# A change to a kernel

A Trainium2 kernel in Tile. Each change is traced through the code before it is run; then its result is given, and at the end why.

## The inputs

From the reference program:

~~~python
D_MODEL = 1024
BATCH = 1
SEQ = 256
DEPTH = 2
CTX_LEN = 256
GRID_W = 64
Q_BLOCK = 128
ROPE_THETA = 10000.0
NORM_EPS = 1e-6
HY_WIDTH = D_MODEL // 4
HY_SHORT = 3
HY_EMB = 33
HY_FILTER_HIDDEN = 64
HY_FAST_DECAY = 0.3
HY_SLOW_DECAY = 1.5
HY_DECAY_TARGET = 1e-2
DIFF_HEADS = 4
DIFF_WIDTH = D_MODEL // 4
DIFF_V_DIM = DIFF_WIDTH // DIFF_HEADS
DIFF_QK_DIM = DIFF_V_DIM // 2
GQA_HEAD_DIM = 64
GQA_WIDTH = D_MODEL // 2
GQA_HEADS = GQA_WIDTH // GQA_HEAD_DIM
GQA_KV_HEADS = GQA_HEADS // 4
GQA_REP = GQA_HEADS // GQA_KV_HEADS
MIX_WIDTH = HY_WIDTH + DIFF_WIDTH + GQA_WIDTH
OFF_DQ = 3 * HY_WIDTH
OFF_DK = OFF_DQ + 2 * DIFF_HEADS * DIFF_QK_DIM
OFF_DV = OFF_DK + 2 * DIFF_HEADS * DIFF_QK_DIM
OFF_GQ = OFF_DV + DIFF_WIDTH
OFF_GK = OFF_GQ + GQA_WIDTH
OFF_GV = OFF_GK + GQA_KV_HEADS * GQA_HEAD_DIM
IN_COLS = OFF_GV + GQA_KV_HEADS * GQA_HEAD_DIM
IN_SPLITS = [OFF_DQ, OFF_DK, OFF_DV, OFF_GQ, OFF_GK, OFF_GV]
D_FF = 256 * math.ceil(8 * D_MODEL / 3 / 256)
~~~

The reference program's inputs, by name, type and shape:

~~~text
x: float32 [1, 256, 1024]
c: float32 [1, 1024]
ctx: float32 [1, 256, 1024]
c_ctx: float32 [1024]
w_ada: float32 [2, 1024, 6144]
b_ada: float32 [2, 6144]
g_mix: float32 [2, 1024]
g_ffn: float32 [2, 1024]
w_in: float32 [2, 1024, 2304]
w_out: float32 [2, 1024, 1024]
hy_conv_w: float32 [2, 3, 768]
hy_conv_b: float32 [2, 768]
hy_w1: float32 [2, 33, 64]
hy_b1: float32 [2, 64]
hy_w2: float32 [2, 64, 64]
hy_b2: float32 [2, 64]
hy_w3: float32 [2, 64, 512]
hy_freq: float32 [2, 64]
hy_skip: float32 [2, 256]
diff_lq1: float32 [2, 32]
diff_lk1: float32 [2, 32]
diff_lq2: float32 [2, 32]
diff_lk2: float32 [2, 32]
diff_subln: float32 [2, 64]
gqa_qnorm: float32 [2, 64]
gqa_knorm: float32 [2, 64]
ffn_wg: float32 [1, 1024, 2816]
ffn_wu: float32 [1, 1024, 2816]
ffn_wd: float32 [1, 2816, 1024]
moe_router: float32 [1, 1024, 8]
moe_wg: float32 [1, 8, 1024, 3584]
moe_wu: float32 [1, 8, 1024, 3584]
moe_wd: float32 [1, 8, 3584, 1024]
g_final: float32 [1024]
~~~

## The kernel

This version passes the check below. Parts that the changes do not touch are left out, as marked.

~~~python
import math
from contextlib import ExitStack
import numpy as np
import concourse.bass as bass
import concourse.tile as tile
from concourse import mybir
from concourse._compat import with_exitstack
F32 = mybir.dt.float32
F32R = mybir.dt.float32r
I32 = mybir.dt.int32
AF = mybir.ActivationFunctionType
OP = mybir.AluOpType
AX = mybir.AxisListType
PSUM = bass.MemoryType.PSUM
D = 1024
KC = D // 128
SEQ = 256
DEPTH = 2
HY = 256
DFF = 2816
NE = 8
DFFE = 3584
EPS = 1e-6
DH, DQK, DV = 4, 32, 64
GH, GKV, GD = 8, 2, 64
OFF_DQ, OFF_DK, OFF_DV, OFF_GQ, OFF_GK = 768, 1024, 1280, 1536, 2048
R_CW, R_CB, R_SKIP, R_SUB, R_B1, R_B2, R_FREQ, R_GM, R_GF, R_BA = 0, 18, 24, 26, 27, 28, 29, 30, 38, 46
R_ALL = 94
MAGIC = 12582912.0
TWO_PI_HI = 6.28125
TWO_PI_MID = float(np.float32(2 * math.pi - 6.28125))
TWO_PI_LO = float(np.float32(2 * math.pi - 6.28125 - np.float64(np.float32(2 * math.pi - 6.28125))))
PI_SAFE = 3.1415925
CAPS = [192, 160, 96, 96, 64, 64, 64, 32]
COLS = [(0, 0, 0, "B"), (128, 1, 0, "B"), (256, 0, 128, "A"), (320, 4, 0, "A"), (384, 5, 0, "A"), (448, 6, 0, "A"),
        (512, 1, 128, "C"), (544, 2, 0, "C"), (576, 2, 32, "C"), (608, 2, 64, "C"), (640, 3, 0, "C"), (672, 3, 32, "C"),
        (704, 3, 64, "C"), (736, 7, 0, "C")]
WIDE = {"B": 128, "A": 64, "C": 32}
RAW = 16
UPS = [(0, 1024), (1024, 1024), (2048, 1024), (3072, 512)]
@with_exitstack
def trunk(ctx: ExitStack, tc: tile.TileContext, I, out, dbg=None):
    nc = tc.nc
    V, S, G, PE = nc.vector, nc.scalar, nc.gpsimd, nc.tensor
    def show(name, ap):
        if dbg is not None and name in dbg:
            nc.sync.dma_start(dbg[name], ap)
    def show4(name, aps):
        if dbg is not None and name in dbg:
            for t, ap in enumerate(aps):
                nc.sync.dma_start(dbg[name][:, t], ap)
    dr = ctx.enter_context(tc.tile_pool(name="spill", bufs=1, space=bass.MemoryType.DRAM))
    kq = ctx.enter_context(tc.tile_pool(name="keep", bufs=1))
    pa = ExitStack()
    kp = pa.enter_context(tc.tile_pool(name="consts", bufs=1))
    psum = pa.enter_context(tc.tile_pool(name="psum", bufs=2, space=PSUM))
    def bank(group, dt=F32):
        return psum.tile([128, 512], dt, name="ps" + group, tag=group, bufs=4 if group == "a" else 2)
    def run(g):
        for _ in g:
            pass
    def merge(*streams):
        done = [0] * len(streams)
        while True:
            left = [(done[j] / n, j) for j, (_, n) in enumerate(streams) if done[j] < n]
            if not left:
                break
            j = min(left)[1]
            next(streams[j][0], None)
            done[j] += 1
        for g, _ in streams:
            run(g)
    def chain(*gens):
        for g in gens:
            yield from g
    def fr(ap):
        return ap.bitcast(F32)
    rows = kp.tile([128, 2, 128], F32, name="rows")
    S.dma_start(rows, I["p_rows"].rearrange("l r c -> r l c"))
    kc1 = kp.tile([128, 386], F32, name="kc1")
    S.dma_start(kc1, I["k_one"])
    sel = kc1[:, 128:386]
    ident = kq.tile([128, 128], F32, name="ident")
    V.tensor_copy(ident, kc1[:, 0:128])
    identr = kq.tile([128, 128], F32R, name="identr")
    V.tensor_copy(identr, kc1[:, 0:128])
    nhalf = kq.tile([128, 16], F32, name="nhalf")
    V.memset(nhalf, -0.5)
    cst = kp.tile([128, KC, 32], F32, name="cst")
    V.memset(cst, 0.0)
    rT, gn, lam = [], [], []
    for i in range(DEPTH):
        rT.append(kp.tile([128, 128], F32, name=f"rT{i}"))
# ... lines 94 to 98 left out
    vecs = kp.tile([128, 2, 256], F32, name="vecs")
    rope = kp.tile([128, 2, 192], F32, name="rope")
    def head_params():
        nc.sync.dma_start(vecs, I["p_vecs"].rearrange("(o l) c -> o l c", o=1).to_broadcast([128, 2, 256]))
        nc.sync.dma_start(rope, I["k_rope"].rearrange("(t p) c -> p t c", p=128))
        for i in range(DEPTH):
            V.tensor_scalar(vecs[:, i, 0:64], vecs[:, i, 0:64], -GD ** -0.5, None, op0=OP.mult)
            gn.append(vecs[:, i, 0:128].rearrange("p (a d) -> p a d", a=2))
            lam.append(kp.tile([128, 1], F32, name=f"lam{i}"))
            ls = kp.tile([128, 2], F32, name="ls", bufs=2)
# ... lines 109 to 114 left out
    C4 = [kp.tile([128, 2, 2, 256], F32R, name=f"c4{j}") for j in range(2)]
    Hf = [None, None]
    def filters():
        with tc.tile_pool(name="flt", bufs=1) as fp:
            feat = fp.tile([33, 256], F32, name="feat")
            nc.sync.dma_start(feat, I["k_feat"])
            w1 = fp.tile([33, 2, 64], F32, name="w1")
            nc.sync.dma_start(w1, I["hy_w1"].rearrange("l k n -> k l n"))
            w2 = fp.tile([128, 128], F32, name="w2")
            V.memset(w2, 0.0)
            w3 = fp.tile([128, 512], F32, name="w3")
# ... lines 126 to 129 left out
            dec = fp.tile([128, 2, 512], F32, name="dec")
            nc.sync.dma_start(dec, I["k_dec"].rearrange("(t p) c -> p t c", p=128))
            dft = []
            for j in range(4):
                raw = wk.tile([128, 2, 256], F32, name="dftraw", tag="t2k", bufs=4)
                nc.sync.dma_start(raw, I["k_dft"][j].rearrange("(t p) k -> p t k", p=128))
                t = C4[j] if j < 2 else fp.tile([128, 2, 2, 256], F32R, name=f"dft{j}")
# ... lines 137 to 141 left out
            for w, r in ((w1.rearrange("k l n -> k (l n)"), R_B1), (w2, R_B2)):
                ps = bank("s")
                PE.matmul(ps[:, 0:256], w, a, start=True, stop=True)
                y = fp.tile([128, 256], F32, name="y", tag="hh")
                k = fp.tile([128, 256], F32, name="k", tag="hl")
# ... lines 147 to 150 left out
                for cc in (TWO_PI_HI, TWO_PI_MID, TWO_PI_LO):
                    V.scalar_tensor_tensor(y, k, -cc, y, op0=OP.mult, op1=OP.add)
                V.tensor_scalar(y, y, PI_SAFE, -PI_SAFE, op0=OP.min, op1=OP.max)
                a = fp.tile([128, 256], F32, name="a")
                S.activation(a, y, AF.Sin)
                yield
            for i in range(DEPTH):
                o = slice(64 * i, 64 * i + 64)
                hd = []
                for t in range(2):
                    ps = bank("s")
                    PE.matmul(ps, a[o, 128 * t:128 * t + 128], w3[o], start=True, stop=True)
                    hd.append(fp.tile([128, 512], F32, name="hd", tag="hd", bufs=2))
                    V.tensor_mul(hd[t], ps, dec[:, t])
                    yield
                Hf[i] = dr.tile([128, 2, 2, 256], F32, name=f"hf{i}")
                for j in range(2):
                    hs = fp.tile([128, 2, 256], F32, name="hs", tag="hs", bufs=2)
# ... lines 169 to 173 left out
                    hh = fp.tile([128, 2, 256], F32R, name="hh", tag="hh")
                    hl = fp.tile([128, 2, 256], F32R, name="hl", tag="hl")
# ... lines 176 to 178 left out
                    hf = fp.tile([128, 2, 256], F32, name="hf", tag="hs", bufs=2)
# ... lines 180 to 189 left out
    wp = pa.enter_context(tc.tile_pool(name="w", bufs=2))
    wk = pa.enter_context(tc.tile_pool(name="wk", bufs=2))
    up = pa.enter_context(tc.tile_pool(name="up", bufs=1))
    def wraw(src, a, b, pool=None, bufs=3):
        raw = (pool or wp).tile([128, a, b], F32, name="raw", tag="raw", bufs=bufs)
        nc.sync.dma_start(raw, src)
        return raw
    def wload(src, a, b, raw=None):
        raw = wraw(src, a, b) if raw is None else raw
        hi = wp.tile([128, a, b], F32R, name="whi", tag="whi")
        lo = wp.tile([128, a, b], F32R, name="wlo", tag="wlo")
        S.activation(hi, raw, AF.Copy)
        V.tensor_sub(lo, raw, fr(hi))
        return hi, lo
    def rows_k(w, c0, n, k0=0, k1=KC):
        return w[128 * k0:128 * k1, c0:c0 + n].rearrange("(k p) n -> p k n", p=128)
    def mm3(ps, l, r, first, last):
        PE.matmul(ps, l[0], r[0], start=first, stop=False)
        PE.matmul(ps, l[0], r[1], start=False, stop=False)
        PE.matmul(ps, l[1], r[0], start=False, stop=last)
    held, ada_tag = {}, ["t"]
    def ada_part(i, v, *pool, hbs=(0, 1)):
        if (i, v) not in held:
            held[i, v] = wk.tile([128, D], F32, name="adp", tag="adp", bufs=2)
# ... lines 214 to 225 left out
    def ada_cols(i, v, r=None, *pool, hbs=(0, 1)):
        yield from ada_part(i, v, *pool, hbs=hbs)
        adp = held.pop((i, v)) if 1 in hbs else held[i, v]
        ps = bank("t")
        k0, k1 = 4 * hbs[0], 4 * hbs[-1] + 4
        for k in range(k0, k1):
            PE.matmul(ps[:, 2 * k:2 * k + 2], adp[:, 128 * k:128 * k + 128], sel[:, 0:2], start=True, stop=True)
        if 0 in hbs:
            cols[i, v] = kp.tile([128, KC, 2], F32, name=f"col{i}{v}")
# ... lines 235 to 243 left out
    def ada_rows(i, v, dst):
        adp = held.pop((i, v))
        S.dma_start(adp[2:3], I["b_ada"][i:i + 1, D * v:D * v + D])
        for hb in range(2):
            sl = slice(512 * hb, 512 * hb + 512)
            for s, d in enumerate(dst):
                ps = bank("t")
                PE.matmul(ps, sel[:, 2 + 128 * s:130 + 128 * s], adp[:, sl], start=True, stop=True)
                S.activation(d[:, sl], ps, AF.Copy)
    def ada_sum(i, v, n, then, *args):
        acc = [wk.tile([128, D], F32, name="acc", tag="aTl" if s else "aTh") for s in range(n)]
        for k in range(KC):
            for hb in range(2):
                sl = slice(512 * hb, 512 * hb + 512)
                raw = wk.tile([128, 512], F32, name="raw", tag="t2k", bufs=4)
                c0 = D * v + 512 * hb
                nc.sync.dma_start(raw, I["w_ada"][i, 128 * k:128 * k + 128, c0:c0 + 512])
                for s, a in enumerate(acc):
                    c = cst[:, k, s:s + 1]
                    if k == 0:
# ... lines 264 to 269 left out
    def sum_cols(i, v, acc, ones, r=None):
        n = len(acc)
        ps = bank("t")
        for k in range(KC):
# ... lines 274 to 276 left out
        cols[i, v] = kp.tile([128, KC, n], F32, name=f"col{i}{v}")
# ... lines 278 to 283 left out
    def sum_rows(i, v, acc, ones, dst):
        for hb in range(2):
            sl = slice(512 * hb, 512 * hb + 512)
            row = wk.tile([1, 512], F32, name="brow", tag="t2k", bufs=4)
            S.dma_start(row, I["b_ada"][i:i + 1, D * v + 512 * hb:D * v + 512 * hb + 512])
            for a, d in zip(acc, dst):
                V.tensor_add(a[0:1, sl], a[0:1, sl], row)
                ps = bank("t")
                PE.matmul(ps, ones, a[:, sl], start=True, stop=True)
                S.activation(d[:, sl], ps, AF.Copy)
    def load_x(s):
        xs = [wk.tile([128, D], F32, name="xn", tag="aTl" if s else "aTh") for _ in range(2)]
        for t in range(2):
            nc.sync.dma_start(xs[t], I["ctx" if s else "x"][0, 128 * t:128 * t + 128])
        return xs
    def normed(H, s, xs=None):
        ss = wk.tile([128, 2, 2], F32, name="ss", tag="ss", bufs=2)
        rs = wk.tile([128, 2], F32, name="rs", tag="rs", bufs=2)
        if xs is None:
            srcs = H[2 * s:2 * s + 2]
            xs = [wk.tile([128, D], F32, name="xn", tag="aTl" if s else "aTh") for _ in range(2)]
        else:
            srcs = xs
        for hb in range(2):
            for t in range(2):
                sq = wk.tile([128, 512], F32, name="sq", tag="e", bufs=5)
# ... lines 310 to 316 left out
    def turn_x(xs, k2):
        ps = bank("ts"[k2 % 2])
        for kk in range(2):
            for t in range(2):
                k = 2 * k2 + kk
                PE.transpose(ps[:, 256 * kk + 128 * t:256 * kk + 128 * t + 128], xs[t][:, 128 * k:128 * k + 128], ident)
        return ps
    def modulate(s, ps, k2, col_a, col_b, uh, ul):
        tk = slice(256 * s, 256 * s + 256)
        u = wk.tile([128, 2, 256], F32, name="u", tag="t2k", bufs=4)
        for kk in range(2):
            k = 2 * k2 + kk
            S.activation(u[:, kk], ps[:, 256 * kk:256 * kk + 256], AF.Identity, bias=col_b[:, k, s:s + 1],
                         scale=col_a[:, k, s:s + 1])
        V.tensor_copy(uh[:, 2 * k2:2 * k2 + 2, tk], u)
        V.tensor_sub(ul[:, 2 * k2:2 * k2 + 2, tk], u, fr(uh[:, 2 * k2:2 * k2 + 2, tk]))
    def norm_T(col_a, col_b, uh, ul, xss):
        for s, xs in enumerate(xss):
            for k2 in range(KC // 2):
                modulate(s, turn_x(xs, k2), k2, col_a, col_b, uh, ul)
    def xblock(u, w, c0, n, tiles, take, pst=None, done=0):
        uh, ul = u
        kc = 1024 // n
        pst = pst or {}
        for k0 in range(done, KC, kc):
            hi, lo = wload(rows_k(w, c0, n, k0, k0 + kc), kc, n)
            for t, a, b in tiles:
# ... lines 344 to 354 left out
    def rope_apply(src, nm, half, c, s, tag):
        w = 2 * half
        t1 = wk.tile([128, nm, w], F32, name="t1", tag=tag, bufs=2)
        t2 = wk.tile([128, nm, w], F32, name="t2", tag=tag + "b", bufs=1)
        V.tensor_mul(t1, src, c[:, None, :].to_broadcast([128, nm, w]))
        for j in range(2):
            V.tensor_mul(t2[:, :, j * half:(j + 1) * half], src[:, :, (1 - j) * half:(2 - j) * half],
                         s[:, None, j * half:(j + 1) * half].to_broadcast([128, nm, half]))
        V.tensor_add(t1, t1, t2)
        return t1
    evac_n = [0]
    def evac(dst, src):
        evac_n[0] += 1
        if evac_n[0] % 2:
            S.activation(dst, src, AF.Copy)
        else:
            V.tensor_copy(dst, src)
    def softmax_block(ps, n, e, ssum):
        nm = wk.tile([128, 1], F32, name="nm", tag="nm", bufs=4)
        V.tensor_reduce(nm, ps[:, 0:n], axis=AX.X, op=OP.min)
        S.activation(e[:, 0:n], ps[:, 0:n], AF.Exp, bias=nm, scale=-1.0, accum_out=ssum)
    pair = {}
    def half_of(tag):
        if tag in pair:
            return pair.pop(tag)
        t = wk.tile([128, 2, 4, 128], F32, name="two", tag=tag, bufs=2)
        pair[tag] = t[:, 1]
        return t[:, 0]
    def to_keys(a, nk):
        ps = bank("t")
        for c in range(nk):
            PE.transpose(ps[:, 128 * c:128 * c + 128], a[:, 128 * c:128 * c + 128], ident)
        at = half_of("aTh")
        evac(at[:, 0:nk], ps[:, 0:128 * nk].rearrange("p (c q) -> p c q", q=128))
        return at
    blocks = [0]
    def etile():
        blocks[0] += 1
        if blocks[0] % 9 < 5:
            return wk.tile([128, 512], F32, name="e", tag="e", bufs=5)
        return half_of("aTl").rearrange("p c q -> p (c q)")
    def staged(units, lags, *stages):
        for n in range(len(units) + lags[-1]):
            for j, f in reversed(list(zip(lags, stages))):
                if 0 <= n - j < len(units):
                    f(*units[n - j])
            yield
    def keys_of(s):
        return (0, 4) if s == 0 else (2, 2)
    def mixer(i, u, streams, pools, begun, first, extra):
# ... lines 405 to 408 left out
        def take_dqk(t, ps):
# ... lines 410 to 414 left out
            st = wk.tile([128, 16, 3, 32], F32R, name="st", tag="st", bufs=1)
# ... lines 416 to 430 left out
        def take_dv(t, ps):
            evac(dv[:, t], ps[:, 0:256])
        dqk = xblock(u, w, OFF_DQ, 512, [(t, 0 if t < nq else 256, 512) for t in range(4)], take_dqk, begun, 4 if begun else 0)
        ap_ = pools("mix")
        qT = ap_.tile([96, 8, ntok], F32R, name="qT", tag="X1")
        kT = ap_.tile([96, 8, 512], F32R, name="kT", tag="X2")
        dv = ap_.tile([128, 4, 256], F32, name="dv", tag="vh")
# ... lines 438 to 440 left out
        od = ap_l.tile([128, 2 * streams, 256], F32, name="od", tag="od")
        E, SM, AT, PV = {}, {}, {}, {}
        def values(ps, h, at, v, kt0, nk):
            for c in range(nk):
                PE.matmul(ps[:, 64 * h:64 * h + 64], at[:, c], v[:, kt0 + c], start=(c == 0), stop=(c == nk - 1))
        def d_scores(s, qt, h):
            kt0, nk = keys_of(s)
            n, q0 = 128 * nk, 256 * s + 128 * qt
            if h == 0:
                SM[s, qt] = wk.tile([128, 2, DH], F32, name="sm", tag="sm", bufs=2)
# ... lines 451 to 459 left out
        def d_weights(s, qt, h):
            n = 128 * keys_of(s)[1]
            es, sm = E.pop((s, qt, h)), SM[s, qt]
            r = wk.tile([128, 1], F32, name="smr", tag="smr", bufs=2)
            V.reciprocal(r, sm[:, 1, h:h + 1])
            V.scalar_tensor_tensor(r, r, lam[i], sm[:, 0, h:h + 1], op0=OP.mult, op1=OP.mult)
            V.scalar_tensor_tensor(es[0][:, 0:n], es[1][:, 0:n], r, es[0][:, 0:n], op0=OP.mult, op1=OP.add)
            E[s, qt, h] = es[0]
        def d_turn(s, qt, h):
            AT[s, qt, h] = to_keys(E.pop((s, qt, h)), keys_of(s)[1])
        def d_values(s, qt, h):
            if h == 0:
                PV[s, qt] = bank("a")
            ps = PV[s, qt]
            values(ps, h, AT.pop((s, qt, h)), dv[:, :, 64 * h:64 * h + 64], *keys_of(s))
            if h == DH - 1:
                sm = SM[s, qt][:, 0]
                V.reciprocal(sm, sm)
                V.tensor_mul(od[:, 2 * s + qt].rearrange("p (h d) -> p h d", d=DV),
                             ps[:, 0:256].rearrange("p (h d) -> p h d", d=DV),
                             sm[:, :, None].to_broadcast([128, DH, DV]))
        d_units = [(s, qt, h) for s in range(streams) for qt in range(2) for h in range(DH)]
        d_attn = staged(d_units, (0, 1, 2, 3), d_scores, d_weights, d_turn, d_values)
        keys = (ap_l if streams == 2 else hp).tile([128, 2, GKV, 512], F32R, name="keys",
                                                   tag="keys" if streams == 2 else "H1")
        kg, kgl = keys[:, 0], keys[:, 1]
        gv = ap_l.tile([128, 4, GKV * GD], F32, name="gv", tag="gv")
        gt_ = [None, None]
        qg = []
        for j in range(2):
            tab = wk.tile([128, 2, 2, GD], F32, name="tab", tag=f"tab{j}", bufs=1)
# ... lines 491 to 497 left out
        def head_norm(src, nh, t, j):
            sq = wk.tile([128, nh, GD], F32, name="hsq", tag="t2k", bufs=4)
            ss = wk.tile([128, nh], F32, name="hss", tag=f"hss{j}", bufs=2)
            rs = wk.tile([128, nh], F32, name="hrs", tag=f"hrs{j}", bufs=2)
# ... lines 502 to 507 left out
            else:
                r = wk.tile([128, nh, GD], F32, name="r", tag="rp", bufs=2)
# ... lines 510 to 512 left out
        def take_gq(g):
            def take(t, ps):
                r = head_norm(ps[:, 0:256].rearrange("p (h d) -> p h d", d=GD), 4, t, 0)
                st = wk.tile([128, 4, 2, GD], F32R, name="gst", tag="e", bufs=5)
                S.activation(st[:, :, 0], r, AF.Copy)
                V.tensor_sub(st[:, :, 1], r, fr(st[:, :, 0]))
                sf = st.rearrange("p h a d -> p h (a d)")
                ps = bank("t", F32R)
                for m in range(4):
                    PE.transpose(ps[:, 128 * m:128 * m + 128], sf[:, m], identr)
                evac(qg[0][:, 4 * g:4 * g + 4, 128 * t:128 * t + 128], fr(ps).rearrange("p (m q) -> p m q", q=128))
            return take
        def take_gkv(t, ps):
            r = head_norm(ps[:, 0:128].rearrange("p (h d) -> p h d", d=GD), GKV, t, 1)
            st = wk.tile([128, 2, GKV, 2, GD], F32R, name="kst", tag="kst", bufs=2)
# ... lines 528 to 538 left out
        x0 = ap_l.tile([128, 2, ntok], F32, name="x0", tag="x0")
        vv = ap_l.tile([128, 2, ntok], F32, name="vv", tag="vv")
        def short_conv(ct, ps, dst):
            r = rT[i]
            S.activation(dst, ps, AF.Identity, bias=r[:, R_CB + ct:R_CB + ct + 1],
                         scale=r[:, R_CW + 6 + ct:R_CW + 7 + ct])
            d3 = dst.rearrange("p (s t) -> p s t", t=256)
            p3 = ps.rearrange("p (s t) -> p s t", t=256)
            V.scalar_tensor_tensor(d3[:, :, 1:256], p3[:, :, 0:255], r[:, R_CW + ct:R_CW + ct + 1],
                                   d3[:, :, 1:256], op0=OP.mult, op1=OP.add)
            V.scalar_tensor_tensor(d3[:, :, 0:255], p3[:, :, 1:256], r[:, R_CW + 12 + ct:R_CW + 13 + ct],
                                   d3[:, :, 0:255], op0=OP.mult, op1=OP.add)
        def hy_blocks():
            for grp in (2, 1, 0):
# ... lines 553 to 562 left out
                for j in range(2):
# ... lines 564 to 566 left out
                    elif grp == 1:
                        x1 = wk.tile([128, 512], F32, name="x1", tag="t2k", bufs=4)
# ... lines 569 to 577 left out
        qg.append(ap_.tile([128, GH, ntok], F32R, name="qg", tag="X1"))
        for g in range(2):
            run(xblock(u, w, OFF_GQ + 256 * g, 256, [(t, 0, 256) for t in range(nq)], take_gq(g)))
        yh = up.tile([128, KC, ntok], F32R, name="yh", tag="uh")
        yl = up.tile([128, KC, ntok], F32R, name="yl", tag="ul")
        def split_y(c, src):
            S.activation(yh[:, c], src, AF.Copy)
            V.tensor_sub(yl[:, c], src, fr(yh[:, c]))
        def g_scores(s, qt, h):
            kt0, nk = keys_of(s)
            n, q0, g = 128 * nk, 256 * s + 128 * qt, h // 4
            keys = slice(128 * kt0, 128 * kt0 + n)
            if h == 0:
                SM[s, qt] = wk.tile([128, GH], F32, name="sm1", tag="sm", bufs=2)
            ps = bank("s")
            PE.matmul(ps[:, 0:n], qg[0][:, h, q0:q0 + 128], kg[:, g, keys], start=True, stop=False)
            PE.matmul(ps[:, 0:n], qg[0][:, h, q0:q0 + 128], kgl[:, g, keys], start=False, stop=True)
            e = wk.tile([128, 512], F32, name="e", tag="e", bufs=5)
            softmax_block(ps, n, e, SM[s, qt][:, h:h + 1])
            E[s, qt, h] = e
        def g_turn(s, qt, h):
            e, nk = E.pop((s, qt, h)), keys_of(s)[1]
            if h % 4 == 0:
                AT[s, qt, h // 4] = [wk.tile([128, 4, 2, 128], F32, name="two", tag=tag, bufs=2) for tag in ("aTh", "aTl")]
            ps = bank("t")
            for c in range(nk):
                PE.transpose(ps[:, 128 * c:128 * c + 128], e[:, 128 * c:128 * c + 128], ident)
            evac(AT[s, qt, h // 4][h % 2][:, 0:nk, h % 4 // 2], ps[:, 0:128 * nk].rearrange("p (c q) -> p c q", q=128))
        def g_values(s, qt, h):
            if h % 4 < 3:
                return
            if h == 3:
                PV[s, qt] = bank("a")
            g, at = h // 4, AT.pop((s, qt, h // 4))
            kt0, nk = keys_of(s)
            for c in range(nk):
                for p in range(2):
                    PE.matmul(PV[s, qt][64 * p:64 * p + 64, 256 * g:256 * g + 256], gv[:, kt0 + c, GD * g:GD * g + GD],
                              at[p][:, c], start=(c == 0), stop=(c == nk - 1), tile_position=(0, 64 * p),
                              skip_group_check=True)
        def g_finish(s, qt, h):
# ... lines 619 to 622 left out
            rb = wk.tile([128, GH, GD], F32, name="rb", tag="t2k", bufs=4)
# ... lines 624 to 628 left out
            rt = wk.tile([128, 512], F32, name="rt", tag="t2k", bufs=4)
# ... lines 630 to 637 left out
        hfs = ap_.tile([128, 2, 2, 256], F32, name="hfs", tag="vh")
        G.dma_start(hfs, Hf[i])
        def hy_conv():
            vt = [p.tile([128, 2, streams, 256], F32R, name=f"vt{a}", tag=t)
# ... lines 642 to 652 left out
            Y = ap_.tile([128, 2, 2, 2, ntok], F32R, name="Y", tag="X2")
            for kt in range(2):
# ... lines 655 to 664 left out
                for o, (a, b) in enumerate(((hr, hi_), (hi_, hr))):
                    t = [wk.tile([128, streams, 256], F32, name="pt", tag="t2k", bufs=4) for _ in range(2)]
# ... lines 667 to 676 left out
            for ct in range(2):
# ... lines 678 to 684 left out
                yt = wk.tile([128, 512], F32, name="yt", tag="t2k", bufs=4)
# ... lines 686 to 690 left out
        def diff_norm():
            on = wk.tile([128, 4, 256], F32, name="on", tag="st", bufs=1)
            for t in range(nq):
                p3 = od[:, t].rearrange("p (h d) -> p h d", d=64)
                sq = wk.tile([128, DH, 64], F32, name="dsq", tag="t2k", bufs=4)
                ss = wk.tile([128, DH], F32, name="dss", tag="dss", bufs=2)
                rs = wk.tile([128, DH], F32, name="drs", tag="drs", bufs=2)
# ... lines 698 to 704 left out
            for c in range(2):
# ... lines 706 to 708 left out
                yt = wk.tile([128, 512], F32, name="yt", tag="t2k", bufs=4)
# ... lines 710 to 733 left out
    def residual(ps, t, hb, gate, H):
        sl = slice(512 * hb, 512 * hb + 512)
        tmp = wk.tile([128, 512], F32, name="tmp", tag="t2k", bufs=4)
        V.tensor_mul(tmp, ps, gate[:, sl])
        V.tensor_add(H[t][:, sl], H[t][:, sl], tmp)
    def dense_ffn(u, gate, H, ap_):
        FT = DFF // 128
        half = FT // 2
        for fh in range(2):
            hh = ap_.tile([128, half, 512], F32R, name="hh", tag="hh")
            hl = ap_.tile([128, half, 512], F32R, name="hl", tag="hl")
            for f0 in range(0, half, 2):
# ... lines 746 to 759 left out
                for j in range(nf):
                    pg, pu = pst[j]
                    sg = wk.tile([128, 512], F32, name="sg", tag="t2k", bufs=4)
# ... lines 763 to 766 left out
            for hb in range(2):
                pst = [bank(g) for g in "stst"]
                for f0 in range(0, half, 2):
                    nf = min(2, half - f0)
                    r0 = 128 * (fh * half + f0)
                    hi, lo = wload(I["ffn_wd"][0][r0:r0 + 128 * nf, 512 * hb:512 * hb + 512]
# ... lines 773 to 781 left out
    def new_u():
        uh = up.tile([128, KC, 512], F32R, name="uh", tag="uh")
        ul = up.tile([128, KC, 512], F32R, name="ul", tag="ul")
        return uh, ul
    def gates(i, v, n, pool):
        gts = [pool.tile([128, D], F32, name="gt", tag=f"gt{s}") for s in range(n)]
        ada_rows(i, v, gts)
        return gts
    AP = 8
    def begin():
        pst = {t: bank("a") for t in range(4)}
        def products(ts, ws):
            for t in ts:
                tk = slice(128 * t, 128 * t + 128)
                for k in range(4):
                    hi, lo = [x[:, k % 2] for x in ws[k // 2]]
                    mm3(pst[t], (u[0][:, k, tk], u[1][:, k, tk]), (hi, lo), k == 0, False)
        ET = mybir.EngineType
        with tc.tile_pool(name="start", bufs=1) as stp, tc.manual_schedule(
                engines={ET.PE, ET.Activation, ET.DVE, ET.SP}):
            def ada(v, hb):
                run(ada_cols(0, v, R_GM if v else None, stp, 8, hbs=(hb,)))
            def mod(s, ps, k2):
                modulate(s, ps, k2, cols[0, 1], cols[0, 0], *u)
# ... lines 806 to 828 left out
    H = hp = None
    for i in range(DEPTH):
# ... lines 831 to 838 left out
        with ExitStack() as mx:
            def pools(name):
                return mx.enter_context(tc.tile_pool(name=f"{name}{i}", bufs=1))
# ... lines 842 to 844 left out
        if H is None:
            hp = ctx.enter_context(tc.tile_pool(name="res", bufs=1, side="right"))
            H = []
            for j, nm in enumerate(("x", "ctx")):
                h = hp.tile([128, 2, D], F32, name="H", tag=f"H{j}")
                S.dma_start(h, I[nm].rearrange("o (t p) d -> p (o t) d", p=128))
                H += [h[:, 0], h[:, 1]]
        with tc.tile_pool(name=f"prj{i}", bufs=1) as gp:
            gt = [held.pop((i, 2))] if last else gates(i, 2, n, gp)
            run(project(y, I["w_out"][i], 2 * n, gt, H))
        show4(f"h{i}", H)
        if not last:
            u = new_u()
            norm_T(cols[i, 4], cols[i, 3], *u, [normed(H, s) for s in range(2)])
            with tc.tile_pool(name="ffn", bufs=1) as fp:
                gt = [fp.tile([128, D], F32, name="gt", tag=f"gt{s}") for s in range(n)]
                for v in (2, 5):
                    held[i + 1, v] = wk.tile([128, D], F32, name="adp", tag="adp", bufs=2)
                ones = fp.tile([128, 128], F32, name="ones")
# ... lines 864 to 874 left out
    ud = [dr.tile([128, KC, 256], F32, name=f"ud{a}") for a in range(2)]
    hd = dr.tile([128, 2, D], F32, name="hd")
# ... lines 877 to 880 left out
    mr = ctx.enter_context(tc.tile_pool(name="moer", bufs=1, side="right"))
    gtf = mr.tile([128, D], F32, name="gtf")
    with tc.tile_pool(name="route", bufs=1) as rp:
        krow = rp.tile([128, 392], F32, name="krow")
# ... lines 885 to 889 left out
        slot = krow[:, 200:392]
        ones = rp.tile([128, 128], F32, name="ones")
        V.memset(ones, 1.0)
        tri = rp.tile([128, 128], F32, name="tri")
        S.dma_start(tri, I["k_tri"])
        rw = rp.tile([128, KC, NE], F32, name="rw")
        S.dma_start(rw, I["moe_router"][0].rearrange("(k p) e -> p k e", p=128))
        rws = rp.tile([128, KC, 2, NE], F32R, name="rws")
# ... lines 898 to 904 left out
        lt = rp.tile([16, 256], F32, name="lt")
# ... lines 906 to 909 left out
        lp = rp.tile([128, 2, 2, NE], F32, name="lp")
        V.tensor_copy(lp.rearrange("p t a e -> p (t a e)"), ps[:, 0:32])
        lg = rp.tile([128, 2, NE], F32, name="lg")
        V.tensor_add(lg, lp[:, :, 0], lp[:, :, 1])
        S.activation(gtf, held.pop((i, 5)), AF.Copy)
        utok = [mr.tile([128, 2, D], F32R, name="utok", tag="hA", bufs=2), hp.tile([128, 2, D], F32R, name="utok", tag="H1")]
        for a in range(2):
# ... lines 917 to 922 left out
        def place(val, n, name):
# ... lines 924 to 926 left out
            gt1 = rp.tile(sh, F32, name=name + "_gt")
            eq1 = rp.tile(sh, F32, name=name + "_eq")
            pl = rp.tile([128, n, NE], F32, name=name + "_pl")
# ... lines 930 to 935 left out
        mask = rp.tile([128, 2, NE], F32, name="mask")
        V.tensor_scalar(mask, place(lg, 2, "l"), 2.0, None, op0=OP.is_lt)
        lm = rp.tile([128, 2], F32, name="lm")
        V.reduce_max(lm, lg, axis=AX.X)
        ge = rp.tile([128, 2, NE], F32, name="ge")
# ... lines 941 to 943 left out
        gs = rp.tile([128, 2], F32, name="gsum")
        V.reduce_sum(gs, ge, axis=AX.X)
        V.reciprocal(gs, gs)
        gates_e = mr.tile([128, 2, NE], F32, name="gates_e")
# ... lines 948 to 954 left out
        cnt = rp.tile([128, 1, NE], F32, name="cnt")
        V.tensor_copy(cnt[:, 0], pc[:, 0:8])
        pos = rp.tile([128, 2, NE], F32, name="pos")
        V.scalar_tensor_tensor(pos, mask, -1000.0, pc[:, 8:24].rearrange("p (t e) -> p t e", e=8), op0=OP.mult,
                               op1=OP.add)
        perm = rp.tile([128, NE, NE], F32, name="perm")
        V.tensor_tensor(perm, place(cnt, 1, "c")[:, 0, None, :].to_broadcast([128, NE, NE]), rr, op=OP.is_equal)
        def permuted(val, n, dst):
            sh = [128, n, NE, NE]
            tmp = rp.tile(sh, F32, name="ptmp", bufs=2)
            V.tensor_mul(tmp, val[:, :, None, :].to_broadcast(sh), perm[:, None].to_broadcast(sh))
            V.reduce_sum(dst, tmp, axis=AX.X)
        cs = rp.tile([128, 1, NE], F32, name="cs")
        permuted(cnt, 1, cs)
        ov = rp.tile([128, NE], F32, name="ov")
        V.tensor_tensor(ov, cs[:, 0], capr, op=OP.is_gt)
        ctl = rp.tile([128, 9], F32, name="ctl")
        V.reduce_sum(ctl[:, 8:9], ov, axis=AX.X)
        et = rp.tile([128, NE, NE], F32, name="et")
        V.tensor_mul(et, perm, ee)
        V.reduce_sum(ctl[:, 0:8], et, axis=AX.X)
        ctli = mr.tile([128, 9], I32, name="ctli")
        V.tensor_copy(ctli, ctl)
        posr = rp.tile([128, 2, NE], F32, name="posr")
        permuted(pos, 2, posr)
        gates_r = mr.tile([128, 2, NE], F32, name="gates_r")
        permuted(gates_e, 2, gates_r)
        pick = mr.tile([128, 2, 768], F32R, name="pick")
# ... lines 983 to 990 left out
    def ex(r):
        if r not in ids:
            v = nc.values_load(ctli[0:1, r:r + 1], engines=[mybir.EngineType.SP], min_val=0, max_val=NE - 1)
            ids[r] = bass.ds(v, 1)
        return ids[r]
    pm = ctx.enter_context(ExitStack())
    rawp = pm.enter_context(tc.tile_pool(name="raws", bufs=RAW))
    mp = pm.enter_context(tc.tile_pool(name="moe", bufs=1))
    mps = pm.enter_context(tc.tile_pool(name="mps", bufs=4, space=PSUM))
    def mbank(tag, dt=F32):
        return mps.tile([128, 512], dt, name="m" + tag, tag=tag, bufs={"b": 3, "a": 3, "q": 2}[tag])
    def load_raw(src, a, b):
        raw = rawp.tile([128, a, b], F32, name="raw", tag="raw")
        nc.sync.dma_start(raw, src)
        return raw
    newest = [None]
    def split_w(raw, a, b):
        hi = mp.tile([128, a, b], F32R, name="whi", tag="whi", bufs=2)
        lo = mp.tile([128, a, b], F32R, name="wlo", tag="wlo", bufs=2)
        S.activation(hi, raw, AF.Copy)
        newest[0] = V.tensor_sub(lo, raw, fr(hi))
        return hi, lo
    def mload(src, a, b):
        return split_w(load_raw(src, a, b), a, b)
    def wblock(w, e, r0, nr, c0, ncol):
        src = w[0][e, r0:r0 + nr, c0:c0 + ncol]
        return src.rearrange("o (k p) n -> p (o k) n", p=128)
    WG, WU, WD = I["moe_wg"], I["moe_wu"], I["moe_wd"]
    NF = DFFE // 128
    xs, acc = {}, []
    units = {r: [] for r in range(NE)}
    for c0, r, _, kind in COLS:
        u = units[r]
        if kind == "C" and u and u[-1][0] == "C" and len(u[-1]) == 2:
            u[-1] += (c0,)
        else:
# ... lines 1027 to 1029 left out
    def after(n, fn, *args):
        due.setdefault(now[0] + n, []).append((fn, args))
    def drive(rounds):
        flat = [(n, s) for n, rnd in enumerate(rounds) for s in rnd]
        raws, tiles, ahead = {}, {}, [0, 0]
        def load(upto):
            while ahead[0] < min(upto, len(flat)):
                raws[ahead[0]] = load_raw(flat[ahead[0]][1][1](), *flat[ahead[0]][1][2])
                ahead[0] += 1
        def split(rnd):
            while ahead[1] < len(flat) and flat[ahead[1]][0] <= rnd:
                s = flat[ahead[1]][1]
                load(ahead[1] + 1)
                raw = raws.pop(ahead[1])
                tiles[ahead[1]] = (raw,) + (split_w(raw, *s[2]) if s[3] else ())
                ahead[1] += 1
        load(RAW)
        first_tokens()
        split(0)
        n = 0
        with tc.manual_schedule(engines={mybir.EngineType.PE}):
            old = []
            for r, rnd in enumerate(rounds):
                for s, t in old:
                    s[3](t)
                old = [(s, tiles[n + i]) for i, s in enumerate(rnd) if s[3]]
                for i, s in enumerate(rnd):
                    if s[4]:
                        s[4](tiles[n + i])
                    tiles.pop(n + i)
                n += len(rnd)
                split(r + 1)
                load(n + RAW)
                for fn, args in due.pop(now[0], []):
                    fn(*args)
                now[0] += 1
                if r == len(rounds) - 3:
                    places(rnd[-1][0])
                    fin.append(Final())
            while due:
                now[0] = min(due)
                for fn, args in due.pop(now[0]):
                    fn(*args)
    def beside(main, others, tail):
        out, j, n = [], 0, len(main) // 2
        for i in range(n):
            upto = (i + 1) * (len(others) - tail) // n
            out.append(main[2 * i:2 * i + 2] + others[j:upto])
            j = upto
        while j < len(others):
            out.append(others[j:j + 4])
            j += 4
        return out
    def weave(*streams):
        out, done = [], [0] * len(streams)
        total = [sum(map(len, g)) * (1 if i else 0.8) for i, g in enumerate(streams)]
        while any(streams):
            j = min((done[j] / total[j], j) for j in range(len(streams)) if streams[j])[1]
            g = streams[j].pop(0)
            done[j] += len(g)
            out += g
        return out
    def gather(c0, n, dst):
        for k in range(KC):
            ps = mbank("b")
            for a in range(2):
                o = ps[:, n * a:n * a + n] if len(dst) > 1 else ps[:, 0:n]
                for t in range(2):
                    PE.matmul(o, utok[a][:, t, 128 * k:128 * k + 128], pick[:, t, c0:c0 + n],
                              start=(t == 0 and (len(dst) > 1 or a == 0)), stop=(t == 1 and (len(dst) > 1 or a == 1)))
            if len(dst) > 1:
                for j, x in enumerate(dst):
                    evac(x[:, k], ps.rearrange("p (a s) -> p a s", a=2)[:, :, 128 * j:128 * j + 128])
            else:
                evac(dst[0][:, k], ps[:, 0:n])
    def mm_few(o, n, xs_, w, first, last):
        for j, x in enumerate(xs_):
            s = x.shape[1]
            for h in range(128 // s):
                PE.matmul(o[s * h:s * h + s, n * j:n * j + n], x, w[:, n * h:n * h + n], start=first and j == 0, stop=last,
                          tile_position=(0, s * h), skip_group_check=True)
    def products(r, dense, few, load, shape):
        fns = [fn if any((u[0] == "B") == (fn is dense) for u in units[r]) else None for fn in (dense, few)]
        return r, load, shape, *fns
    def up(r, fb):
# ... lines 1115 to 1118 left out
        def step(j, k0):
            first, last = k0 == 0, k0 + kn == KC
            def dense(wt):
# ... lines 1122 to 1125 left out
                for i in range(kn):
                    k = k0 + i
                    for h, oh in enumerate(o):
                        cs = slice(512 * h, 512 * h + 512)
                        mm3(oh, (x[:, k, 0], x[:, k, 1]), (wt[1][:, i, cs], wt[2][:, i, cs]), first and i == 0,
# ... lines 1131 to 1133 left out
            def few(wt):
                for u in units[r]:
                    if u[0] != "B":
                        if first:
                            bk[u] = [mbank(ring)]
                        for i in range(kn):
                            mm_few(bk[u][0], width * WIDE[u[0]] // 128, [x[:, k0 + i] for x in xs[u]], wt[0][:, i],
                                   first and i == 0, last and i == kn - 1)
                        if last:
                            activate(u, r, fb, j, bk[u])
# ... lines 1144 to 1146 left out
    def activate(u, r, fb, j, o):
        w = UPS[fb][1] * WIDE[u[0]] // 128 * (len(u) - 1)
        if j == 0:
            n = 8 * WIDE[u[0]] * (len(u) - 1)
            half[u] = mp.tile([128, n], F32, name="sg", tag={1024: "big", 512: "sgA", 256: "sgC"}[n],
                              bufs=2 if n == 1024 else 3)
        sg = half[u]
        for h, oh in enumerate(o):
            n = min(512, w - 512 * h)
            s = sg[:, 512 * h:512 * h + n]
            if j == 0:
# ... lines 1158 to 1161 left out
    def turn(u, r, fb, h, s):
        q = mbank("q")
        n = s.shape[1] // 128
        for c in range(n):
            PE.transpose(q[:, 128 * c:128 * c + 128], s[:, 128 * c:128 * c + 128], ident)
        w, m = WIDE[u[0]], len(u) - 1
        f0, g, n = UPS[fb][0] // 128, 128 // w, n // m
        for j in range(m):
            q4 = q[:, 128 * n * j:128 * n * j + 128 * n].rearrange("p (c s) -> p c s", s=128)
            if u[0] == "B":
                if h == 0:
                    hB[r, fb] = mp.tile([128, UPS[fb][1] // 128, 128], F32, name="hB", tag="hB" if fb < 3 else "hB3",
                                        bufs=3 if fb < 3 else 1)
                evac(hB[r, fb][:, 4 * h:4 * h + n], q4)
            else:
                if fb == 0 and j == 0:
                    hF[u] = mr.tile([128, NF, m, w], F32, name="hF", tag="hA" if m * w == 64 else "hC",
# ... lines 1179 to 1181 left out
    def down(r):
        o, cut = {}, {}
        ring = "b" if units[r][0][0] == "B" else "a"
        def step(f):
            first, last = f == 0, f == NF - 1
            def dense(wt):
# ... lines 1188 to 1191 left out
                if f % 2 == 0:
                    s = mp.tile([128, 2, 2, 128], F32R, name="stB", tag="stB", bufs=2)
# ... lines 1194 to 1197 left out
                s = cut[0]
                for h, oh in enumerate(o[u]):
                    cs = slice(512 * h, 512 * h + 512)
                    mm3(oh, (s[:, 0, f % 2], s[:, 1, f % 2]), (wt[1][:, 0, cs], wt[2][:, 0, cs]), first, last)
# ... lines 1202 to 1204 left out
            def few(wt):
                for u in units[r]:
                    if u[0] != "B":
                        if first:
                            o[u] = [mbank(ring)]
                        mm_few(o[u][0], 8 * WIDE[u[0]], [hF[u][:, f, j] for j in range(len(u) - 1)], wt[0][:, 0],
                               first, last)
                        if last:
                            take(u, o[u])
                if last and units[r][0][0] != "B":
                    after(0, finish, r)
# ... lines 1216 to 1218 left out
    def take(u, o):
        ys[u] = []
        n = min(512, 8 * WIDE[u[0]] * (len(u) - 1))
        for ob in o:
            tag = "big" if u[0] == "B" else "yA" if n == 512 else "yC"
            y = mp.tile([128, 2, n], F32R, name="y" + u[0], tag=tag, bufs=1 if tag == "yA" else 2)
            src = ob[:, 0:n]
            if fin:
                src = mp.tile([128, n], F32, name="yg", tag="sgA", bufs=3)
# ... lines 1228 to 1232 left out
    def places(r):
        for u in units[r]:
            w = WIDE[u[0]]
            for j, c0 in enumerate(u[1:]):
                if u[0] == "B":
                    pds = [pick[:, t, c0:c0 + 128] for t in range(2)]
                else:
                    g = 128 // w
                    pd = mp.tile([128, 2, g, w], F32R, name="pd", tag="pt")
# ... lines 1242 to 1246 left out
                p = mp.tile([128, 2, 128], F32R, name="pt" + u[0], tag="ptF", bufs=6)
                evac(p, fr(q[:, 0:256]).rearrange("p (t s) -> p t s", s=128))
                pts[u, j] = p
    def finish(r):
        if not fin:
            places(r)
        n = 256 if any(u[0] == "C" for u in units[r]) else 512
        cells = [(c0, t) for c0 in range(0, D, n) for t in range(2)]
        for j, (c0, t) in enumerate(sorted(cells, key=lambda x: x[1]) if fin else cells):
            after(1 + j // 2, scatter, r, t, c0, n)
    fin = []
    def scatter(r, t, c0, n):
        o = mbank("q")[:, 0:n]
        ops = []
        for u in units[r]:
            w = WIDE[u[0]]
            for j in range(len(u) - 1):
                for a in range(2):
                    if u[0] == "B":
                        ops.append((pts[u, j][:, t], ys[u][c0 // 512][:, a, c0 % 512:c0 % 512 + n]))
                    else:
                        q, i = divmod(c0, 8 * w)
                        i += 8 * w * j
                        ops.append((pts[u, j][w * q:w * q + w, t], ys[u][0][w * q:w * q + w, a, i:i + n]))
        for j, (l, m) in enumerate(ops):
            PE.matmul(o, l, m, start=(j == 0), stop=(j == len(ops) - 1))
        sl = acc[0][:, t, c0:c0 + n]
        g = gates_r[:, t, r:r + 1]
        if not fin:
            V.scalar_tensor_tensor(sl, o, g, sl, op0=OP.mult, op1=OP.add)
        else:
            with tc.issue_after(newest[0].ins):
                sl = fin[0].o[t][:, c0:c0 + n]
                V.scalar_tensor_tensor(sl, o, g, sl, op0=OP.mult, op1=OP.add)
                fin[0].add(t, c0 // 512)
    def whole(r):
        return [g for fb in range(len(UPS)) for g in up(r, fb)] + down(r)
    def flat(groups):
        return [s for g in groups for s in g]
    class Final:
        def __init__(self):
            self.gf = mp.tile([128, D], F32, name="gf", tag="xB")
            nc.sync.dma_start(self.gf, I["g_final"].rearrange("(o d) -> o d", o=1).to_broadcast([128, D]))
            fo = hp.tile([128, 2, D], F32, name="fo", tag="H0")
            nc.sync.dma_start(fo, hd)
            self.o = [fo[:, t] for t in range(2)]
            self.sq = mp.tile([128, 512], F32, name="fsq", tag="sgA", bufs=3)
            self.ss = mp.tile([128, 2, 3], F32, name="fss", tag="fss")
            self.gy = mp.tile([128, 512], F32, name="gy", tag="sgA", bufs=3)
# ... lines 1296 to 1300 left out
        def add(self, t, hb):
            o = self.o[t][:, 512 * hb:512 * hb + 512]
            S.activation(self.sq, o, AF.Square, accum_out=self.ss[:, t, hb:hb + 1])
            (V if hb else G).tensor_mul(o, o, self.gf[:, 512 * hb:512 * hb + 512])
            if hb == 1:
                o, ss = self.o[t], self.ss[:, t]
                V.tensor_add(ss[:, 2:3], ss[:, 0:1], ss[:, 1:2])
                V.tensor_scalar(ss[:, 2:3], ss[:, 2:3], 1.0 / D, EPS, op0=OP.mult, op1=OP.add)
                G.tensor_tensor(ss[:, 2:3], ss[:, 2:3], nhalf[:, 0:1], op=OP.pow)
                V.tensor_scalar(o[:, 0:512], o[:, 0:512], ss[:, 2:3], None, op0=OP.mult)
                S.activation(o[:, 512:1024], o[:, 512:1024], AF.Copy, scale=ss[:, 2:3])
                nc.sync.dma_start(out[0, 128 * t:128 * t + 128], o)
    def first_tokens():
        xB = [mp.tile([128, KC, 2, 128], F32R, name="xB", tag="xB"),
              hp.tile([128, KC, 2, 128], F32R, name="xB", tag="H0")]
        gather(0, 256, xB)
        xF = mp.tile([128, KC, 512], F32, name="xF", tag="xF")
        gather(256, 512, [xF])
        for r in range(NE):
            for u in units[r]:
                w = WIDE[u[0]]
                xs[u] = xB[u[1] // 128] if u[0] == "B" else [xF[:, :, c0 - 256:c0 - 256 + w] for c0 in u[1:]]
        acc.append(hp.tile([128, 2, D], F32, name="acc", tag="H1"))
        G.memset(acc[0], 0.0)
    drive(beside(flat(whole(1) + whole(0)), weave(whole(7), whole(2) + whole(3)) + flat(whole(4) + whole(5) + whole(6)),
                 32))
    flag = nc.values_load(ctli[0:1, 8:9], min_val=0, max_val=NE)
    with tc.If(flag > 0):
        G.memset(acc[0], 0.0)
        uT = [mp.tile([128, KC, 256], F32R, name=f"uT{a}", tag=("xB", "xF")[a]) for a in range(2)]
        for a in range(2):
            for kh in range(2):
                raw = rawp.tile([128, 4, 256], F32, name="raw", tag="raw")
                nc.sync.dma_start(raw, ud[a][:, 4 * kh:4 * kh + 4])
                S.activation(uT[a][:, 4 * kh:4 * kh + 4], raw, AF.Copy)
        for e in range(NE):
            es = slice(e, e + 1)
            d = [[mbank("b"), mbank("ba"[t])] for t in range(2)]
            for fb in range(DFFE // 256):
                hh = mp.tile([128, 2, 256], F32R, name="hh", tag="big", bufs=2)
                hl = mp.tile([128, 2, 256], F32R, name="hl", tag="big", bufs=2)
                sg = mp.tile([128, 512], F32, name="sgf", tag="sgA", bufs=3)
                for a, w in enumerate((WG, WU)):
                    ps = [mbank("a")[:, 0:256] for _ in range(2)]
                    for kh in range(2):
# ... lines 1346 to 1427 left out
_INS = ["x", "ctx", "w_ada", "b_ada", "w_in", "w_out", "hy_w1", "hy_w2", "hy_w3", "ffn_wg", "ffn_wu", "ffn_wd",
        "moe_router", "moe_wg", "moe_wu", "moe_wd", "g_final"]
def kernel(**inputs):
# ... lines 1431 to 1433 left out
    arrays, I = {}, {}
# ... lines 1435 to 1437 left out
    for n, a in data.items():
        arrays[f"in_{n}_dram"] = a
        I[n] = nc.dram_tensor(f"in_{n}_dram", a.shape, mybir.dt.from_np(a.dtype), kind="ExternalInput").ap()
    out = nc.dram_tensor("out_0_dram", (1, SEQ, D), F32, kind="ExternalOutput").ap()
# ... lines 1442 to 1446 left out
~~~

## The check

Each version is built for the chip and then run in the instruction-level simulator with its race detector on. The run must end, and the outputs must be finite and agree with the reference within bounds. A version can fail by a data race, a semaphore race, a deadlock, NaN or inf, wrong values, a read of memory that it has not written, or a refusal by the build. The simulator fills memory that was never written with NaN and refuses most reads of bytes that still belong to an earlier tile. Tile gives a tile its slot at its first write; tiles of one tag take their slots in the order in which the code first writes them, while other ready work may be reordered; a deadlock over slots is found when the kernel is built.

## Change 1, to the kernel above

~~~diff
--- before.py
+++ after.py
@@ -36,7 +36,7 @@
         (512, 1, 128, "C"), (544, 2, 0, "C"), (576, 2, 32, "C"), (608, 2, 64, "C"), (640, 3, 0, "C"), (672, 3, 32, "C"),
         (704, 3, 64, "C"), (736, 7, 0, "C")]
 WIDE = {"B": 128, "A": 64, "C": 32}
-RAW = 16
+RAW = 15
 UPS = [(0, 1024), (1024, 1024), (2048, 1024), (3072, 512)]
 @with_exitstack
 def trunk(ctx: ExitStack, tc: tile.TileContext, I, out, dbg=None):
@@ -1080,15 +1080,10 @@
             out.append(others[j:j + 4])
             j += 4
         return out
-    def weave(*streams):
-        out, done = [], [0] * len(streams)
-        total = [sum(map(len, g)) * (1 if i else 0.8) for i, g in enumerate(streams)]
-        while any(streams):
-            j = min((done[j] / total[j], j) for j in range(len(streams)) if streams[j])[1]
-            g = streams[j].pop(0)
-            done[j] += len(g)
-            out += g
-        return out
+    def even(main, *others):
+        n = len(main) // 2
+        return [main[2 * i:2 * i + 2] + [s for o in others for s in o[len(o) // n * i:len(o) // n * (i + 1)]]
+                for i in range(n)]
     def gather(c0, n, dst):
         for k in range(KC):
             ps = mbank("b")
@@ -1221,7 +1216,7 @@
         n = min(512, 8 * WIDE[u[0]] * (len(u) - 1))
         for ob in o:
             tag = "big" if u[0] == "B" else "yA" if n == 512 else "yC"
-            y = mp.tile([128, 2, n], F32R, name="y" + u[0], tag=tag, bufs=1 if tag == "yA" else 2)
+            y = mp.tile([128, 2, n], F32R, name="y" + u[0], tag=tag, bufs={"big": 2, "yA": 1, "yC": 3}[tag])
             src = ob[:, 0:n]
             if fin:
                 src = mp.tile([128, n], F32, name="yg", tag="sgA", bufs=3)
@@ -1322,8 +1317,8 @@
                 xs[u] = xB[u[1] // 128] if u[0] == "B" else [xF[:, :, c0 - 256:c0 - 256 + w] for c0 in u[1:]]
         acc.append(hp.tile([128, 2, D], F32, name="acc", tag="H1"))
         G.memset(acc[0], 0.0)
-    drive(beside(flat(whole(1) + whole(0)), weave(whole(7), whole(2) + whole(3)) + flat(whole(4) + whole(5) + whole(6)),
-                 32))
+    drive(even(flat(whole(1)), flat(whole(2) + whole(3)), flat(whole(7)))
+          + beside(flat(whole(0)), flat(whole(4) + whole(5) + whole(6)), 32))
     flag = nc.values_load(ctli[0:1, 8:9], min_val=0, max_val=NE)
     with tc.If(flag > 0):
         G.memset(acc[0], 0.0)
~~~

### Trace

1. Hunks in order.
 - `RAW = 15`: the pool "raws" gets `bufs=15`, and `load(RAW)` and `load(n + RAW)` prefetch one tile fewer.
 - `weave` is replaced by `even`, which interleaves step by step instead of by whole groups.
 - `take`: tag "yC" goes from 2 slots to 3; "yA" stays at 1 and "big" at 2.
 - `drive(...)`: experts 1, 2+3 and 7 run together, then 0 beside 4, 5, 6. This alters the PE order, the lifetimes in PSUM rings "b", "a", "q", and those of tags sgA, sgC, hA, hC, yA, yC, ptF.

2. Does `even` drop or repeat steps? A raw tile holds 1024 floats per partition at the widths seen. `up` is partly left out, but widths 1024 and 512 with `k0 + kn == KC` suggest 16+16+16+8 = 56 steps, and `down` has NF = 28. So `whole` has 84. Then n = 42, 168//42 = 4 and 84//42 = 2. Trip 0 gives main 0..1, r2 0..3, r7 0..1. Trip 21 starts r3 at step 84. Trip 41 gives main 82..83, r3's last four, r7 82..83. Nothing is left over, and order within each expert is kept. `beside` then has 84 against 252 with tail 32: 42 rounds plus 8 of four. The total is 92 rounds, with r6 still last for `places(rnd[-1][0])`.

3. Can the raw ring starve with 15 slots and 8 steps a round? Round 0 loads 0..14. After it n = 8, `split(1)` needs 8..15, and its `load(ahead[1] + 1)` fetches 15 into a slot freed by an already written round 0 reader. `load(23)` then covers 8..22, exactly 15 tiles. A middle round repeats this: tile n+14 takes the place of n-1, whose `few` and `split_w` reads precede it in code. The printed dense products read `wt[1]` and `wt[2]`, not the raw. Eight is below 15, so the ring turns.

4. whi/wlo have 2 slots. Only experts 0 and 1 have a "B" unit, so `s[3]` is set for two steps a round, as in the old arrangement. The split for round r+1 waits on the deferred dense of round r, which opens round r+1 on PE ahead of anything needing the new tiles. No cycle.

5. PSUM ring "a", 3 banks; `down` prints the ring choice, `up`'s is left out. r2 has units (544,576) and (608): two banks. r7 has one. Previously groups were serialised; now all three are open together. Round 0 takes three; r2 ends k=7 in round 1 and `activate` frees two; round 2 asks for two. r7 ends in round 3 and asks again in round 4. In round 12 r2 starts fb 3 with two banks while r7 starts fb 1 j=1 with one: three. At round 21 r3 takes the two that r2's `take` freed in round 20. Never above three. These are separate banks, so one group's start flag clears no other's written-bits: the Trainium skill gives a first matmul's clearing as covering one 2 KiB bank on the quadrants written.

6. Ring "b": r1 needs two dense banks plus one for its C unit, which is three and the same main order as before. At round 42 r1's deferred last dense runs, then r0's A unit takes the bank freed by r1's C `take` in round 41; r0's dense asks in round 43. That holds provided the `take`s find output slots, which step 7 checks.

7. Output slots. r2's `take` in round 20 uses yA and one yC; `after(0, finish, r)` puts its 8 cells in rounds 21..24, freeing both. In round 41 r1's C unit, r3's single and r7 all take "yC": three, matching the new count. With two, the third would have waited on scatters. r3's pair takes the single yA, free since round 24. Next yA users: r4 near round 58, r5 near 74, r0 at 83, r6 at 91, each several rounds apart against two scatter rounds. Closed by `"yC": 3`.

8. "ptF" has 6 slots. r3's three and r7's one are made at round 41, r1's two after its dense ends in round 42: six, and r2's were free after round 24. Exactly enough. "big": r1's two y tiles hold it; its cells run c0 = 0, 256, 512, 768, so the first y frees about round 44 if the hidden dense line uses `after(0, ...)`. r0's first sg comes in round 46. Main ran at this pace before too.

9. sgC, 3 slots, for r1, r7 and r2/r3: could an activation wait on a `turn` that PE reaches only behind it? The `turn` delay is left out. r2 holds [1, 3+d], then [5, 7+d]; r1 and r7 hold [3, 7+d], then [11, ...]. The tight place is round 12, where fb 3 ends j=0 one round after fb 2 ended. With d = 1 a fourth request waits until the end of round 12, and no PE instruction before that `turn` needs its bank. A larger d could bite.

10. hC holds r1, r7 and one of r2/r3: three at once. Its count is left out. The old order also kept r1, r7 and r2 open together near round 20, and with two slots r1's `turn` copies would have filled the q ring and stalled PE ahead of the end of r2's `down`. The demand is therefore not raised. hA: r2, then r3, then r0 and one of r4..r6: two.

11. Is hF written before `down` reads it? r2's fb 3 ends in round 13; f = 24..27 are read in round 20. r7 ends fb 3 in round 27 and reads those in rounds 40 and 41. There is room.

12. Space: one raw tile less is -4096 bytes per partition; one more yC of [128, 2, 256] is +2048. Net shrinkage.

13. Values: scatters into `acc` reach the same cells in another order, through `scalar_tensor_tensor` with dependencies tracked. All experts' tokens and picks are built in `first_tokens` and earlier, before round 0. Only rounding order changes.

14. Weighing: no certain fault was found. The riskiest access is the triple "yC" write in round 41 with six ptF tiles alive, closed by `bufs={"big": 2, "yA": 1, "yC": 3}[tag]` and `bufs=6`. The remaining risk is a slot deadlock through the unseen `turn` delay. The forecast is a pass.

Verdict before the run: it passes the check (chance of passing: 84 in 100).

### Result

The version passed the check. It also gave the right result on a Trainium2 chip.

## Why change 1 passed

A near version deadlocked:

~~~text
DeadlockException: Deadlock detected!
Tile yC_13355 (needed by I-13356, InstActivation from kernel.py::1224) is waiting for a slot of tag 'yC' (without tag= or offset=, a tile's tag is its name) of pool 'moe' (bufs=2); all of that tag's slots are held by yC_13290, yC_13344.
Tile pd_14536 (needed by I-14537, InstTensorCopy from kernel.py::1237) is waiting for a slot of tag 'pt' of pool 'moe' (bufs=1); all of that tag's slots are held by pd_13498.
Tile whi_13447 (needed by I-13449, InstActivation from kernel.py::1010) is waiting for a slot of tag 'whi' (without tag= or offset=, a tile's tag is its name) of pool 'moe' (bufs=2); all of that tag's slots are held by whi_13358, whi_13362.
[cut]
~~~

From that version to this one:

~~~diff
--- before.py
+++ after.py
@@ -37,5 +37,5 @@
         (704, 3, 64, "C"), (736, 7, 0, "C")]
 WIDE = {"B": 128, "A": 64, "C": 32}
-RAW = 16
+RAW = 15
 UPS = [(0, 1024), (1024, 1024), (2048, 1024), (3072, 512)]
 @with_exitstack
@@ -1217,5 +1217,5 @@
         for ob in o:
             tag = "big" if u[0] == "B" else "yA" if n == 512 else "yC"
-            y = mp.tile([128, 2, n], F32R, name="y" + u[0], tag=tag, bufs=1 if tag == "yA" else 2)
+            y = mp.tile([128, 2, n], F32R, name="y" + u[0], tag=tag, bufs={"big": 2, "yA": 1, "yC": 3}[tag])
             src = ob[:, 0:n]
             if fin:
~~~

The tightest place is round 41. `even` makes experts 1, 3 and 7 end together, and each has a single 32-wide "C" unit, so `n = min(512, 8 * WIDE[u[0]] * (len(u) - 1))` is 256 and each `take` asks for tag "yC". That is three tiles at once, and `bufs={"big": 2, "yA": 1, "yC": 3}[tag]` has a slot for each.

With two, the near version stopped: `yC_13355` waits while `yC_13290` and `yC_13344` hold both. By code order these are likely expert 7's tile behind those of experts 1 and 3. The wait cannot clear. `finish` runs for experts 3 and 7 at the end of round 41, and `after(1 + j // 2, scatter, ...)` puts eight cells of each in rounds 42 to 45. PE's order is fixed by `manual_schedule`, so expert 7's first scatter, which reads the missing tile, stands before expert 3's last, which frees a slot. Expert 1's scatters come later still. The waits of `whi_13447` and `pd_14536` are likely PE stopped there.

The deciding rule, from the code and the message: under a fixed PE order, and with no other slot of the tag to come free, a slot's release must not stand on PE behind the work that needs that slot.

The trace in hindsight. Step 7 decided it: three "yC" tiles in round 41, matched by the new count. It stops at "the third would have waited on scatters"; the scatter order of experts 3 and 7 makes that wait endless, as the near run shows.

Step 14 is false in "in round 41 with six ptF tiles alive": in round 41 there are four, three of expert 3 and one of expert 7; by step 8's own account expert 1's two follow in round 42.

Steps 5, 8, 9 and 10 rest partly on left-out lines: `up`'s ring, the end of `dense`, the `turn` delay, the "hC" count. The pass settles for the build that none of these deadlocks.

To carry over. When streams are re-interleaved under a fixed PE order so that several end in one round, count the output tiles of each tag alive there, and check that no slot's last reader stands behind the first reader of the tile waiting for it.
